# A change to a kernel

A Trainium2 kernel in raw Bass. Each change is traced through the code before it is run; then its result is given, and at the end why.

## The inputs

From the reference program:

~~~python
D_MODEL = 1024
BATCH = 1
SEQ = 512
DEPTH = 2
DEC_BATCH = 8
DEC_SEQ = 4
PAST_LEN = 2048
PAGE_SIZE = 128
SSM_GROUP = 16
N_GROUPS = D_MODEL // SSM_GROUP
SSM_STATE = 64
HEAD_DIM = 64
N_HEADS = D_MODEL // HEAD_DIM
N_KV_HEADS = 4
Q_PER_KV = N_HEADS // N_KV_HEADS
WINDOW = 128
NUM_BUCKETS = 32
MAX_DISTANCE = 128
D_FF = ((8 * D_MODEL // 3 + 127) // 128) * 128
CONV_WIDTH = 3
PLE_DIM = 256
N_A_LAYERS = DEPTH // 2
N_B_LAYERS = DEPTH - N_A_LAYERS
EPS = 1e-6
kernel_name = 'yoco_s5_swa_sink_convffn_step'
~~~

The reference program's inputs, by name, type and shape:

~~~text
x_prompt: float32 [1, 512, 1024]
x_sample: float32 [8, 4, 1024]
state_ssm_re: float32 [1, 8, 64, 64]
state_ssm_im: float32 [1, 8, 64, 64]
state_ffn_conv: float32 [2, 8, 2, 5632]
cache_k_win: float32 [8, 128, 4, 64]
cache_v_win: float32 [8, 128, 4, 64]
p_prompt: float32 [2, 1, 512, 256]
p_sample: float32 [2, 8, 4, 256]
g_mix: float32 [2, 1024]
g_ffn: float32 [2, 1024]
g_ple: float32 [2, 1024]
ssm_lam_re: float32 [1, 64, 64]
ssm_lam_im: float32 [1, 64, 64]
ssm_log_dt: float32 [1, 64]
ssm_b_re: float32 [1, 64, 64, 16]
ssm_b_im: float32 [1, 64, 64, 16]
ssm_c_re: float32 [1, 64, 16, 64]
ssm_c_im: float32 [1, 64, 16, 64]
ssm_d: float32 [1, 1024]
w_glu: float32 [1, 1024, 2048]
b_glu: float32 [1, 2048]
g_kv: float32 [1024]
w_k: float32 [1024, 256]
w_v: float32 [1024, 256]
k_norm: float32 [64]
w_q: float32 [1, 1024, 1024]
q_norm: float32 [1, 64]
sinks: float32 [1, 16]
w_o: float32 [1, 1024, 1024]
rel_bias: float32 [32, 16]
w_up: float32 [2, 1024, 5632]
conv_w: float32 [2, 3, 5632]
conv_b: float32 [2, 5632]
w_down: float32 [2, 2816, 1024]
w_ple_in: float32 [2, 256, 1024]
w_ple_gate: float32 [2, 1024, 1024]
~~~

## The kernel

This version passes the check below. Parts that the changes do not touch are left out, as marked.

~~~python
import math
from contextlib import ExitStack
import numpy as np
import concourse.bass as bass
from concourse import mybir
F32 = mybir.dt.float32
F32R = mybir.dt.float32r
I32 = mybir.dt.int32
ALU = mybir.AluOpType
ACT = mybir.ActivationFunctionType
AX_X = mybir.AxisListType.X
P = 128
D = 1024
KC = D // P
SEQ = 512
NSEQ = 8
STEPS = 4
NTOK = SEQ + NSEQ * STEPS
HT = NTOK // 2
HP = SEQ // 2
HS_ = HT - HP
NBLK = SEQ // STEPS
# ... lines 23 to 25 left out
PAIRS = 32
# ... lines 27 to 34 left out
KVH = 4
RQ = 4
HD = 64
# ... lines 38 to 51 left out
V_GMIX, V_GFFN, V_GPLE, V_GKV, V_D, V_BGLU, V_KN, V_QN, V_N = 0, 16, 32, 48, 56, 64, 80, 81, 82
# ... lines 53 to 76 left out
class Chain:
    def __init__(self, eng, sem):
        self.eng, self.sem, self.base, self.k, self.i, self.per = eng, sem, 0, 0, None, 0
    def link(self, ins):
        self.k += 1
        ins.then_inc(self.sem, 1)
        at = self.base + self.k
        self.eng.wait_ge(self.sem, at if self.i is None else self.i * self.per + at)
# ... lines 85 to 91 left out
def build(nc, x_prompt, x_sample, state_ssm_re, state_ssm_im, state_ffn_conv, cache_k_win, cache_v_win,
# ... lines 93 to 97 left out
    with ExitStack() as ctx:
# ... lines 99 to 118 left out
        def sem(name):
            name, _ = shared(name)
            if name not in sems:
                sems[name] = ctx.enter_context(nc.semaphore(name))
            return sems[name]
        def before(name):
            return shared(name)[1]
# ... lines 126 to 128 left out
        class Region:
            def __init__(self, at):
                self.at = at
            def __call__(self, name, shape, dt=F32):
                t = nc.alloc_sbuf_tensor_at(name, shape, dt, offset=self.at)
                self.at += (int(np.prod(shape[1:])) * 4 + 31) // 32 * 32
                assert self.at <= base + room - 32, (name, self.at - base - room)
                return t
        perm = Region(base)
        H = perm("H", [P, KC, NTOK])
        n_at = perm.at
        NH = perm("NH", [P, KC, NTOK], F32R)
        nl_at = perm.at
        NL = perm("NL", [P, KC, NTOK], F32R)
        RAW = perm("RAW", [P, 2, SLOT, P])
        SPL = perm("SPL", [P, 2, 2, SLOT, P], F32R)
        WK = perm("WK", [P, 4, WKW])
# ... lines 146 to 149 left out
        VEC = perm("VEC", [P, V_N])
# ... lines 151 to 154 left out
        SQ = WK[:, 0, 0:NTOK]
# ... lines 156 to 168 left out
        xs_at = ph1.at
        BT = ph1("BT", [P, FQ, 2, P])
        PBD = ph1("PBD", [P, FQ, 2, 4, 32])
# ... lines 172 to 175 left out
        xs_room = ph1.at
        UZ = ph1("UZ", [P, 2, FQ, NCOL])
        V = ph1("V", [P, 2, FQ, NBLK])
        T2 = ph1("T2", [P, 2, FQ, NBLK])
        HSV = ph1("HSV", [P, 2, 2, FQ, NCOL])
        T1 = WK[:, 2:4, :].rearrange("p a b -> p (a b)")[:, 0:2 * FQ * NBLK]
        ZT = WK[:, 1, 0:NTOK]
        XS = nc.alloc_sbuf_tensor_at("XS", [P, 5, D], F32, offset=xs_at)
        stg = Region(max(xs_room, xs_at + 5 * D * 4))
# ... lines 185 to 189 left out
        BC = stg("BC", [P, 2, PAIRS, CG])
        TAB = stg("TAB", [P, 2, 512])
        TE = stg("TE", [P, 2, 512])
        LD2 = stg("LD2", [2, PAIRS])
        SEL = stg("SEL", [2, P])
        ff = Region(perm.at)
        AH = ff("AH", [P, FC, NTOK], F32R)
        AL = ff("AL", [P, FC, NTOK], F32R)
        PTH = ff("PTH", [P, 2, NTOK], F32R)
        PTL = ff("PTL", [P, 2, NTOK], F32R)
        CT = ff("CT", [P, 2 * FC, 18])
# ... lines 201 to 244 stand in the diff
        def acc(u):
            return ACC[:, 2 * u:2 * u + 2, 0:HT]
        def halves(row):
            return row.rearrange("p (h t) -> p h t", h=2)
        UPB = ((ACC[:, 0:2, :], ACC[:, 2:4, :]), (SS[:, 0:2, :], MI[:, 0:2, :]))
        def up_acc(s, u):
            return UPB[s][u][:, :, 0:HT]
        def up_conv(s, u):
            return UPB[s][u].rearrange("p b n -> p (b n)")[:, 0:CONV]
        order = [("glu", 16), ("up0", 44), ("down0", 16), ("ple0", 8), ("kv", 4), ("q", 8), ("wo", 8),
                 ("up1", 44), ("down1", 16), ("ple1", 8)]
        first, at_ = {}, 0
        for name, n in order:
            first[name] = at_
            at_ += n
        def strip_of(name, n):
            return n + first[name]
        flat = bias_rows.rearrange("h a n -> h (a n)")
        def window(h0, h1, t0, rows, cols):
            at0 = 127 - t0
            v = flat[h0:h1, at0:at0 + rows * (BW - 1)].rearrange("h (t s) -> h t s", s=BW - 1)
# ... lines 266 to 270 left out
        def _(sp):
# ... lines 272 to 290 left out
            sp.dma_start(VECS[V_GKV:V_GKV + 8, :], g_kv.rearrange("(c p) -> c p", p=P)).then_inc(sem("vec_in"), 16)
# ... lines 292 to 307 left out
            def stream(name, parts):
                def turn(i, free):
                    for u in range(2):
# ... lines 311 to 313 left out
                        for dst, src in todo:
                            sp.dma_start(dst, src).then_inc(LOAD[u], 64 // len(todo))
# ... lines 316 to 346 left out
            for s in range(8):
                p2, r = s // 4, s % 4
                sp.wait_ge(sem("split_done"), strip_of("q", s) - 1)
                for a in range(2):
                    sp.dma_start(RAW[:, s % 2, 0:KC, HD * a:HD * a + HD],
                                 columns(w_q[0], (8 * p2 + 4 * a + r) * HD, HD)).then_inc(LOAD[s % 2], 32)
                if s == 0:
                    sp.wait_ge(sem("rows_out"), 16)
                for k in range(KVH):
                    sp.dma_start(SBT[16 * s:16 * s + 16, k, :], window(RQ * k, RQ * k + RQ, 0, STEPS, WIN + STEPS)).then_inc(sem("sbt_in"), 16)
            sp.wait_ge(sem("tok_done"), 6)
            sp.dma_start(k_win_p[0].rearrange("s k d -> s (k d)"), KTP[:]).then_inc(sem("kv_out"), 16)
            sp.dma_start(v_win_p[0].rearrange("s k d -> s (k d)"), VTOK[:, 3, :]).then_inc(sem("kv_out"), 16)
            for src, cache, out in ((0, cache_k_win, k_win_s), (1, cache_v_win, v_win_s)):
                sp.dma_start(out[:, 0:WIN - STEPS].rearrange("b s k d -> b s (k d)"),
                             cache[:, STEPS:WIN].rearrange("b s k d -> b s (k d)")).then_inc(sem("kv_out"), 16)
                for b in range(NSEQ):
                    sp.dma_start(out[b, WIN - STEPS:WIN].rearrange("s k d -> s (k d)"),
                                 KVS[STEPS * b:STEPS * b + STEPS, src, :]).then_inc(sem("kv_out"), 16)
# ... lines 366 to 373 left out
        def _(pool):
# ... lines 375 to 426 left out
            def split(name, i, u, kt, count):
# ... lines 428 to 430 left out
                if count:
                    pool.wait_ge(sem("strip_done"), n - 1)
# ... lines 433 to 445 left out
        def _(pe):
# ... lines 447 to 453 left out
            mm(SS[:, 0, 64:96], SEL[:], LD2[:], start=True, stop=True).then_inc(sem("lam_turned"), 1)
# ... lines 455 to 470 left out
            turn(SS[:, 1, 0:V_N], VECS[:], V_N).then_inc(sem("vec_made"), 1)
# ... lines 472 to 481 left out
            def sumsq(name, m, start=False, stop=False, row=SQ):
                pe.wait_ge(sem(name + "_sq"), m + 1 + before(name + "_sq"))
                for h in range(2):
                    last = mm(SS[:, h, 0:HT], ONES[:], row[:, HT * h:HT * h + HT], start=start, stop=stop)
                last.then_inc(sem(name + "_summed"), 1)
            def total(name):
                pe.wait_ge(sem(name + "_summed"), KC + before(name + "_summed"))
# ... lines 489 to 507 left out
            def inputs(f):
# ... lines 509 to 513 left out
                for q in range(FQ):
                    rows = slice(32 * q, 32 * q + 32)
# ... lines 516 to 521 left out
                pe.wait_ge(sem("uz_in%d" % (f % 2)), 16 * FQ * STEPS * (f // 2 + 1))
# ... lines 523 to 527 left out
            def outputs(f):
# ... lines 529 to 537 left out
                for i in range(STEPS):
# ... lines 539 to 541 left out
                    for r in range(2):
                        for q in range(FQ):
                            rows = slice(32 * q, 32 * q + 32)
# ... lines 545 to 560 left out
            def product(u, out, kt, k0, xh, xl, start, stop, w0=0, ready=None):
                for k in range(kt):
                    if ready:
                        pe.wait_ge(sem(ready), k0 + k + 1 + before(ready))
                    for n, (w, x) in enumerate(((0, xh), (0, xl), (1, xh))):
                        for h in range(2):
                            last = mm(out[:, h, :], SPL[:, u, w, w0 + k, :], x[:, k0 + k, HT * h:HT * h + HT],
                                      start=start and k == 0 and n == 0, stop=stop and k == kt - 1 and n == 2)
                return last
            def strip(name, i, u, per=2):
                pe.wait_ge(sem("split_done"), i * per + (strip_of(name, u) + 1))
            def glu(i, ready=None, free=True, between=(None, None)):
                for u in range(2):
# ... lines 574 to 578 left out
                    product(u, acc(u), KC, 0, NH, NL, True, True, ready=ready if u == 0 else None).then_inc(sem("strip_done"), 1)
# ... lines 580 to 606 left out
            glu(KC - 1, between=(turn_past, turn_ple))
            def up(l):
                name, norm = "up%d" % l, "n%d" % (1 + 3 * l)
# ... lines 610 to 616 stand in the diff
                pe.wait_ge(sem(norm + "_root"), 1 + before(norm + "_root"))
                one(1, 1, 0)
                pe.wait_ge(sem("p_done%d" % l), 1 + before("p_done%d" % l))
# ... lines 620 to 626 left out
            def down(l):
                name, norm, upn = "down%d" % l, "n%d" % (2 + 3 * l), "up%d" % l
# ... lines 629 to 637 left out
                def one(i, v, first=False, start=False, groups=((), ())):
                    for u in range(2):
                        pe.wait_ge(sem("split_done"), i * 4 + (strip_of(name, 2 * v + u) + 1))
                        if u == 0 and not start:
                            pe.wait_ge(sem(norm + "_h"), i * 2 + (v - 1) + before(norm + "_h"))
                        last = product(u, acc(v), SLOT, SLOT * u, AH, AL, u == 0, u == 1,
                                       ready=upn + "_low" if first else None)
                        last.then_inc(sem("strip_done"), 1)
# ... lines 646 to 655 left out
            def ple(l):
                name, norm = "ple%d" % l, "n%d" % (3 + 3 * l)
                def one(i, u, ready=None, start=False):
                    strip(name, i, u)
                    if not start:
                        pe.wait_ge(sem(norm + "_h"), i * 2 + (u - 1) + before(norm + "_h"))
                    product(u, acc(u), KC, 0, NH, NL, True, True, ready=ready)
                    if ready:
                        total("n%d" % (2 + 3 * l))
                        pe.wait_ge(sem("ct_done%d" % l), FC // 2 + before("ct_done%d" % l))
# ... lines 666 to 672 stand in the diff
                    pe.wait_ge(sem("n6_h"), m + 1 + before("n6_h"))
                    if not first:
                        pe.wait_ge(sem("y_done"), m)
                    for b in range(4):
                        at_ = HT * (b // 2) + P * (b % 2)
                        last = turn(SS[:, u, P * b:P * b + P], (SQ, TT[:])[u][:, at_:at_ + P], P)
# ... lines 679 to 690 left out
                    for m in range(KC):
                        last = turn(ACC[0:32, m // 4, P * (m % 4):P * (m % 4) + P], HSMP[:, m, :], P)
                    last.then_inc(sem("y_turned"), 1)
# ... lines 694 to 700 stand in the diff
                    last = mm(SS[:, h, 0:HT], BONES[:], SQ[:, HT * h:HT * h + HT], start=True, stop=True)
                last.then_inc(sem("head_summed"), 1)
            def turn_tokens():
                pe.wait_ge(sem("head_done"), 2)
                for b in range(4):
                    if b >= 2:
                        pe.wait_ge(sem("tok_done"), b - 1)
                    for c in range(2):
                        last = turn(MI[:, b % 2, P * c:P * c + P],
                                    VT[:, c, HT * (b // 2) + P * (b % 2):HT * (b // 2) + P * (b % 2) + P], P)
# ... lines 711 to 716 left out
                for c in range(2):
                    turn(MI[0:32, 1, P * c:P * c + P], KN[:, c, SEQ:NTOK], P)
                    last = turn(MI[0:32, 1, 256 + P * c:256 + P * c + P], VTS[:, c, :], P)
                last.then_inc(sem("tok_made"), 1)
            for s in range(4):
# ... lines 722 to 728 stand in the diff
                if s in (1, 2):
                    head_sums(s - 1)
# ... lines 731 to 737 stand in the diff
                if s == 2:
                    turn_tokens()
            head_sums(KC + 1)
            groups = [(kv, n) for kv in range(KVH) for n in range(4)]
            NG = len(groups)
            S = ACC[:].rearrange("p (g a) (b n) -> p g (a b) n", g=2, b=2)
            def scores(g):
                kv, n = groups[g]
                p2, r0 = kv // 2, HD * (kv % 2)
                rows = slice(r0, r0 + HD)
                if g >= 2:
                    pe.wait_ge(sem("att_max"), 4 * (g - 1))
                tok = HT * (n // 2) + P * (n % 2)
                for r in range(RQ):
                    k0 = P if n == 0 else 0
                    last = mm(S[:, g % 2, r, k0:256], QN[rows, 4 * p2 + r, tok:tok + P],
                              KN[rows, p2, P * (n - 1) + k0:P * (n + 1)], start=True, stop=True, skip_group_check=True)
                last.then_inc(sem("att_scored"), 1)
            def turn_probs(g):
# ... lines 757 to 760 left out
                for kb in range(1 if n == 0 else 0, 2):
                    for r in range(RQ):
                        last = turn(MI[:, kb, P * r:P * r + P], PB[:, g % 2, r, P * kb:P * kb + P], P)
                last.then_inc(sem("att_turned"), 1)
            def values(g):
                kv, n = groups[g]
                rows = slice(HD * (kv % 2), HD * (kv % 2) + HD)
                pe.wait_ge(sem("att_pt"), g + 1)
                if g >= 2:
                    pe.wait_ge(sem("att_taken"), g - 1)
# ... lines 771 to 774 left out
                last.then_inc(sem("att_out"), 1)
# ... lines 776 to 798 left out
            for kv in (0, 2, 1, 3):
                p2 = kv // 2
                rows = slice(HD * (kv % 2), HD * (kv % 2) + HD)
# ... lines 802 to 817 left out
            for kv in range(KVH):
# ... lines 819 to 822 left out
            for kv in range(KVH):
# ... lines 824 to 827 left out
            pe.wait_ge(sem("att_taken"), NG - 1)
            pe.wait_ge(sem("vc_in"), 16)
            for kv in range(KVH):
                rows = slice(HD * (kv % 2), HD * (kv % 2) + HD)
                mm(SS[rows, 0, P * kv:P * kv + P], KVS[0:32, 1, HD * kv:HD * kv + HD], PTR[0:32, 0, 1, P * kv:P * kv + P],
                   start=True, stop=False, skip_group_check=True)
                for b in range(NSEQ):
                    c0 = P * kv + 16 * b
                    last = mm(SS[rows, 0, c0:c0 + 16], VCS[:, b, HD * kv:HD * kv + HD], PTR[:, 0, 0, c0:c0 + 16],
                              start=False, stop=True, skip_group_check=True)
            last.then_inc(sem("att_out"), 1)
            def wo(i, u, start=False):
# ... lines 840 to 846 stand in the diff
            wo(0, 1, True)
            with pe.Fori(1, KC // 2 - 1) as i:
                wo(i, 0)
                wo(i, 1)
            turn_past(1)
            wo(KC // 2 - 1, 0)
            turn_ple(1)
            wo(KC // 2 - 1, 1)
# ... lines 855 to 858 left out
        def _(act):
            chain = Chain(act, sem("act_chain"))
            A = nc.scalar.activation
            def copy(out, in_, **kw):
                return A(out, in_, ACT.Copy, **kw)
            def store(dst, src):
                act.dma_start(dst, src).then_inc(sem("out"), 16)
                outs[0] += 16
            def square(name, m, src, first=False):
                act.wait_ge(sem(name + "_h"), m + 1 + before(name + "_h"))
# ... lines 869 to 874 stand in the diff
                else:
                    act.wait_ge(sem(name + "_total"), 1 + before(name + "_total"))
                A(halves(RSTD[:]), SS[:, :, 0:HT], ACT.Sqrt, bias=EPSB[:], scale=1.0 / D).then_inc(sem(name + "_root"), 1)
            def high(name, of, g0, dst):
                with act.Fori(0, KC) as i:
                    act.wait_ge(sem(of + "_h"), i + 1 + before(of + "_h"))
                    A(dst[:, i, :], H[:, i, :], ACT.Copy, scale=VEC[:, bass.ds(i + g0, 1)]).then_inc(sem(name + "_high"), 1)
            for r in range(2):
                act.wait_ge(sem("c_made"), r + 1)
                copy(CAC[:, 0, r].rearrange("p q c -> p (q c)"), ACC[:, 2 + r, :]).then_inc(sem("c_turned"), 1)
            for m in range(KC):
                act.wait_ge(sem("x_made"), m + 1)
                copy(halves(H[:, m, :])[:, :, 0:HP], MI[:, m % 2, :].rearrange("p (h t) -> p h t", h=2)).then_inc(sem("x_turned"), 1)
            act.wait_ge(sem("x_made"), KC + 1)
            copy(H[:].rearrange("p m (h t) -> p m h t", h=2)[:, :, :, HP:HT],
# ... lines 890 to 892 left out
            copy(VEC[:], SS[:, 1, 0:V_N]).then_inc(sem("vec_done"), 1)
            act.wait_ge(sem("cp_made"), 1)
            copy(CP[:].rearrange("p l v c -> p (l v c)"), ACC[:, 1, 0:352]).then_inc(sem("vec_done"), 1)
            act.wait_ge(sem("st_made"), 1)
            for r in range(2):
                copy(H0[:, r].rearrange("p b (h q) -> p h b q", h=2),
                     MI[:, r, 0:256].rearrange("p (h b q) -> p h b q", h=2, b=NSEQ)).then_inc(sem("h0_done"), 1)
            for m in range(KC):
                if m >= 2:
                    act.wait_ge(sem("n0_summed"), m - 1 + before("n0_summed"))
                A(WK[:, m % 2, 0:NTOK], H[:, m, :], ACT.Square).then_inc(sem("n0_sq"), 1)
            act.wait_ge(sem("ones_set"), 1)
            root("n0")
            def expand_b(f):
                src = PC[:, f, 0:512].rearrange("p (x c) -> p x c", c=CG)
                dst = PBD[:].rearrange("p q r j (a c) -> p (q r j) a c", a=2)
                copy(dst[0:64, :, 0], src[0:64])
                copy(dst[64:128, :, 1], src[64:128]).then_inc(sem("pbd_ready"), 1)
# ... lines 911 to 923 left out
            def gelu(f):
# ... lines 925 to 930 left out
                copy(NH[:, f, :], ZT).then_inc(sem("z_high"), 1)
            for f in range(KC):
# ... lines 933 to 945 left out
                for q in range(FQ):
                    rows = slice(32 * q, 32 * q + 32)
# ... lines 948 to 971 left out
            copy(VSO[:].rearrange("p r h n -> p (r h n)"), MI[:, 0, :]).then_inc(sem("fs_out"), 1)
# ... lines 973 to 986 left out
            def gate(i):
                act.wait_ge(sem("strip_done"), i * 2 + 1)
                act.wait_ge(sem("glu_taken1"), i)
                A(halves(SG), acc(0), ACT.Sigmoid, bias=VEC[:, bass.ds(i + (V_BGLU + KC), 1)]).then_inc(sem("glu_taken0"), 1)
            act.wait_ge(sem("strip_done"), 1)
            act.wait_ge(sem("z_split"), KC)
            A(halves(SG), acc(0), ACT.Sigmoid, bias=VEC[:, V_BGLU + KC:V_BGLU + KC + 1]).then_inc(sem("glu_taken0"), 1)
# ... lines 994 to 996 left out
            copy(RBR[:], MI[0:16, 0, 0:BW]).then_inc(sem("rb_done"), 1)
# ... lines 998 to 1015 left out
            act.wait_ge(sem("strip_done"), 2 * KC)
            high("n1", "n1", V_GFFN, NH)
            square("n1", KC - 1, H[:, KC - 1, :])
            def up(l):
                name, n0, norm = "up%d" % l, first["up%d" % l], "n%d" % (1 + 3 * l)
# ... lines 1021 to 1024 left out
                def taps(i, s_, u):
# ... lines 1026 to 1028 left out
                    copy(up_conv(s_, u), E[:, 2:2 + CONV], scale=CP[:, l, 3, bass.ds(ch, 1)]).then_inc(sem(name + "_newest"), 1)
                    copy(CT[:, ch, :].rearrange("p (j s) -> p j s", s=2),
                         E[:, TAIL0:TAIL0 + 54].rearrange("p (j s) -> p j s", s=6)[:, :, 0:2]).then_inc(sem(name + "_tail"), 1)
                def body(i, s_, end=False):
                    taps(i, s_, 0)
                    act.wait_ge(sem(name + "_cg"), i + 1 + before(name + "_cg"))
                    A(WK[:, 2, 0:CONV], up_conv(s_, 0), ACT.Silu, bias=CP[:, l, 0, bass.ds(i, 1)]).then_inc(sem(name + "_silu"), 1)
# ... lines 1036 to 1039 left out
                    copy(halves(AH[:, i, :]), up_acc(s_, 0)).then_inc(sem(name + "_high"), 1)
# ... lines 1041 to 1049 left out
            def down(l):
                norm, g0 = "n%d" % (2 + 3 * l), V_GPLE + KC * l
                def take_last(g):
# ... lines 1053 to 1057 left out
                    copy(CTO[:, b, :], MI[0:18, b, :]).then_inc(sem("ct_done%d" % l), 1)
# ... lines 1059 to 1062 left out
                def high_square(m):
                    act.wait_ge(sem(norm + "_h"), m + 1 + before(norm + "_h"))
                    act.wait_ge(sem(norm + "_summed"), m + before(norm + "_summed"))
                    gain = VEC[:, g0 + m:g0 + m + 1] if isinstance(m, int) else VEC[:, bass.ds(m + g0, 1)]
                    A(NH[:, m, :], H[:, m, :], ACT.Copy, scale=gain).then_inc(sem(norm + "_high"), 1)
                    A(SQ, H[:, m, :], ACT.Square).then_inc(sem(norm + "_sq"), 1)
# ... lines 1069 to 1073 left out
                high_square(1)
                for g in range(8, FC // 2):
                    take_last(g)
                with act.Fori(2, KC) as i:
                    high_square(i)
                for b in range(2):
                    act.wait_ge(sem("ct_out%d" % b), 32 * ((FC // 2 + 1 - b) // 2) * (l + 1))
            def ple(l):
                name, norm, nxt, n0 = "ple%d" % l, "n%d" % (2 + 3 * l), "n%d" % (3 + 3 * l), first["ple%d" % l]
                root(norm)
# ... lines 1084 to 1087 left out
                def sig(m, u):
                    A(SG, GATE, ACT.Sigmoid).then_inc(sem(name + "_sig"), 1)
                one(0, True)
                def take_result(m, u):
                    act.wait_ge(sem("y_turned"), m + 1)
                    cols = slice(P * m, P * m + P) if isinstance(m, int) else bass.ds(m * P, P)
                    copy(YS[:, :, cols], SS[:, u, :].rearrange("p (b n) -> p b n", b=4)).then_inc(sem("y_done"), 1)
                def send(i):
                    act.wait_ge(sem("y_done"), i * 2 + 2)
                    cols = slice(2 * P * i, 2 * P * i + 2 * P) if isinstance(i, int) else bass.ds(i * 2 * P, 2 * P)
# ... lines 1098 to 1104 stand in the diff
                    take_result(0, 0)
# ... lines 1106 to 1112 stand in the diff
                            take_result(i * 2 + (u - 1), 1 - u)
# ... lines 1114 to 1122 stand in the diff
            act.wait_ge(sem("rows_out"), 16)
            up(0)
            down(0)
            for t in range(0, P, COPIES):
                act.dma_start(BIAS[t:t + COPIES], window(0, 16, t, COPIES, 256).rearrange("h t s -> t h s")).then_inc(sem("bias_in"), 16)
            act.dma_start(BM[:], consts[:, C_BM:C_BM + 32 + RQ]).then_inc(sem("snk_in"), 16)
            with nc.allow_non_contiguous_dma(reason="a few small vectors"):
                act.dma_start(SNK[:], sinks.to_broadcast([P, 16])).then_inc(sem("snk_in"), 16)
# ... lines 1131 to 1137 stand in the diff
                    act.wait_ge(sem("head_summed"), n)
                A(SQ, src, ACT.Square).then_inc(sem("head_sq"), 1)
            def head_root(n):
# ... lines 1141 to 1143 left out
                A(halves(SG), SS[:, :, 0:HT], ACT.Sqrt, bias=EPSB[:], scale=1.0 / HD).then_inc(sem("head_root"), 1)
            for s in range(12):
# ... lines 1146 to 1153 left out
                if s == 6:
                    for b in range(4):
                        act.wait_ge(sem("tok_made"), b + 1)
                        copy(VTOK[:, b, :], MI[:, b % 2, 0:256]).then_inc(sem("tok_done"), 1)
                    act.wait_ge(sem("tok_made"), 5)
                    copy(KTP[:], MI[:, 0, 0:256]).then_inc(sem("tok_done"), 1)
                    act.wait_ge(sem("tok_made"), 6)
                    copy(KVS[:].rearrange("p a n -> p (a n)"), MI[0:32, 1, :]).then_inc(sem("tok_done"), 1)
# ... lines 1162 to 1165 left out
            def exps(g, w0, w):
                act.wait_ge(sem("att_neg"), g + 1)
                for r in range(4):
                    A(PB[:, g % 2, r, w0:w], PB[:, g % 2, r, w0:w], ACT.Exp, bias=SM[:, g % 2, 1, r:r + 1],
                      accum_out=SM[:, g % 2, 2, r:r + 1])
                A(SM[:, g % 2, 3, :], SM[:, g % 2, 3, :], ACT.Exp).then_inc(sem("att_exp"), 1)
            def take_turned(g):
                act.wait_ge(sem("att_turned"), g + 1)
                if g >= 2:
                    act.wait_ge(sem("att_out"), g - 1)
                kb = 1 if g % 4 == 0 else 0
                copy(PTR[:, g % 2, kb:2, :], MI[:, kb:2, :]).then_inc(sem("att_pt"), 1)
            def take_out(g):
                kv, n = g // 4, g % 4
# ... lines 1180 to 1186 stand in the diff
                    exps(g, P if g % 4 == 0 else 0, 256)
                if 1 <= g <= NG:
                    take_turned(g - 1)
                if g >= 2:
                    take_out(g - 2)
            for g in range(4):
                act.wait_ge(sem("kct_made"), g + 1)
                copy(KCT[:, g // 2, 4 * (g % 2):4 * (g % 2) + 4, :].rearrange("p b n -> p (b n)"), MI[:, g % 2, :]).then_inc(sem("kct_done"), 1)
            act.wait_ge(sem("smp_scored"), 1)
            act.wait_ge(sem("att_out"), NG)
            copy(PTR[:, 0, 0, :], MI[:, 0, :])
            copy(PTR[0:32, 0, 1, :], MI[0:32, 1, :]).then_inc(sem("smp_copied"), 1)
            exps(NG, 0, 160)
            act.wait_ge(sem("att_turned"), NG + 1)
            copy(PTR[:, 0, 0, :], MI[:, 0, :])
            copy(PTR[0:32, 0, 1, :], MI[0:32, 1, :]).then_inc(sem("att_pt"), 1)
            act.wait_ge(sem("att_out"), NG + 1)
# ... lines 1204 to 1224 stand in the diff
            act.wait_ge(sem("y_turned"), KC + 1)
            copy(YSS[:].rearrange("p (a n) -> p a n", a=2), ACC[0:32, 0:2, :]).then_inc(sem("y_done"), 1)
            act.wait_ge(sem("y_done"), KC + 1)
# ... lines 1228 to 1231 left out
        def _(dve):
# ... lines 1233 to 1239 left out
            M_, A_, S_ = ALU.mult, ALU.add, ALU.subtract
# ... lines 1241 to 1244 left out
            link(cp(PR[:, LR:LR + 2, :].rearrange("p a q -> p (a q)"), SS[:, 0, 0:64]))
            cp(pr(X0), SS[:, 0, 64:96]).then_inc(sem("lam_taken"), 1)
# ... lines 1247 to 1405 left out
            def rest(f):
                dve.wait_ge(sem("z_high"), f + 1)
                T(NL[:, f, :], ZT, NH[:, f, :].bitcast(F32), S_).then_inc(sem("z_split"), 1)
# ... lines 1409 to 1425 left out
            def glu(i):
                dve.wait_ge(sem("strip_done"), i * 2 + 2)
                dve.wait_ge(sem("glu_taken0"), i + 1)
                bias = VEC[:, V_BGLU + i:V_BGLU + i + 1] if isinstance(i, int) else VEC[:, bass.ds(i + V_BGLU, 1)]
                STT(halves(NEW), acc(1), bias, halves(SG), A_, M_).then_inc(sem("glu_taken1"), 1)
                dve.wait_ge(sem("glu_taken1"), i + 1)
                T(H[:, i, :], H[:, i, :], NEW, A_).then_inc(sem("n1_h"), 1)
                dve.wait_ge(sem("n1_h"), i + 1 + before("n1_h"))
            def take_small(l):
                dve.wait_ge(sem("cs_done%d" % l), 1 + before("cs_done%d" % l))
                for c in range(2):
                    last = T(halves(PTL[:, c, :])[:, :, HP:HT], MI[:, c, 16 * FC:16 * FC + 32].rearrange("p (h t) -> p h t", h=2),
                             halves(PTH[:, c, :])[:, :, HP:HT].bitcast(F32), S_)
                last.then_inc(sem("cs_low%d" % l), 1)
                dve.wait_ge(sem("p_high%d" % l), 1 + before("p_high%d" % l))
                for c in range(2):
                    last = T(halves(PTL[:, c, :])[:, :, 0:HP], MI[:, c, :].rearrange("p (h t) -> p h t", h=2),
                             halves(PTH[:, c, :])[:, :, 0:HP].bitcast(F32), S_)
                last.then_inc(sem("p_done%d" % l), 1)
            def add_squares(name, m):
                dve.wait_ge(sem(name + "_sq"), m + 1 + before(name + "_sq"))
                T(SQS[:], SQS[:], SQ, A_).then_inc(sem(name + "_summed"), 1)
                dve.wait_ge(sem(name + "_summed"), m + 1 + before(name + "_summed"))
# ... lines 1449 to 1454 left out
            def low(name, m, g0, hi, lo):
                dve.wait_ge(sem(name + "_high"), m + 1 + before(name + "_high"))
                gain = VEC[:, g0 + m:g0 + m + 1] if isinstance(m, int) else VEC[:, bass.ds(m + g0, 1)]
                STT(lo[:, m, :], H[:, m, :], gain, hi[:, m, :].bitcast(F32), M_, S_).then_inc(sem(name + "_split"), 1)
            def lows(name, g0, hi, lo):
                with dve.Fori(0, KC) as i:
                    low(name, i, g0, hi, lo)
# ... lines 1462 to 1468 stand in the diff
                    link(nc.vector.memset(WK[:, u, 0:2], 0.0))
                n0 = first[name]
                def conv(i, s_, u):
                    E, C, a = WK[:, u, :], up_conv(s_, u), up_acc(s_, u)
                    what, ch = name + ("_gate", "_val")[u], i + FC * u
                    dve.wait_ge(sem("strip_done"), i * 2 + (n0 + u + 1))
                    T(E[:, 2:2 + SEQ].rearrange("p (h t) -> p h t", h=2), a[:, :, 0:HP], halves(RSTD[:])[:, :, 0:HP], M_)
                    T(E[:, 2 + SEQ:EXT].rearrange("p (h b s) -> p h b s", h=2, s=6)[:, :, :, 2:6],
                      a[:, :, HP:HT].rearrange("p h (b t) -> p h b t", t=STEPS),
                      halves(RSTD[:])[:, :, HP:HT].rearrange("p h (b t) -> p h b t", t=STEPS), M_).then_inc(sem(what), 1)
                    dve.wait_ge(sem(name + "_newest"), i * 2 + u + 1 + before(name + "_newest"))
                    STT(C, E[:, 1:1 + CONV], CP[:, l, 2, bass.ds(ch, 1)], C, M_, A_).then_inc(sem(name + "_tap"), 1)
                    dve.wait_ge(sem(name + "_tap"), i * 2 + u + 1 + before(name + "_tap"))
                    STT(C, E[:, 0:CONV], CP[:, l, 1, bass.ds(ch, 1)], C, M_, A_).then_inc(sem(name + ("_cg", "_cv")[u]), 1)
                def body(i, s_):
# ... lines 1484 to 1487 left out
                    S, C, out, bias = WK[:, 2, :], up_conv(s_, 1), up_acc(s_, 0), CP[:, l, 0, bass.ds(i + FC, 1)]
                    STT(out[:, :, 0:HP], C[:, 0:SEQ].rearrange("p (h t) -> p h t", h=2), bias,
                        S[:, 0:SEQ].rearrange("p (h t) -> p h t", h=2), A_, M_)
                    def smp(x):
                        return x.rearrange("p (h b s) -> p h b s", h=2, s=6)[:, :, :, 0:STEPS]
                    STT(out[:, :, HP:HT].rearrange("p h (b t) -> p h b t", t=STEPS), smp(up_conv2(s_)), bias,
                        smp(S[:, 2 + SEQ:EXT]), A_, M_).then_inc(sem(name + "_prod"), 1)
                    dve.wait_ge(sem(name + "_high"), i + 1 + before(name + "_high"))
                    T(halves(AL[:, i, :]), out, halves(AH[:, i, :]).bitcast(F32), S_).then_inc(sem(name + "_low"), 1)
# ... lines 1497 to 1502 left out
            def add_chunks(stage, norm, per, g0=None):
                def two(i):
                    for u in range(2):
                        dve.wait_ge(sem("strip_done"), i * (2 * per) + (first[stage] + per * (u + 1)))
                        T(halves(H[:, i * 2 + u, :]), acc(u), halves(H[:, i * 2 + u, :]), A_).then_inc(sem(norm + "_h"), 1)
                        if g0 is not None:
                            dve.wait_ge(sem(norm + "_h"), i * 2 + (u + 1) + before(norm + "_h"))
                            low(norm, i * 2 + u, g0, NH, NL)
                        if not (stage == "wo" and isinstance(i, int) and u == 1):
                            add_squares(norm, i * 2 + u)
                link(nc.vector.memset(SQS[:], 0.0))
                with dve.Fori(0, KC // 2 - 1) as i:
                    two(i)
                if stage == "wo":
                    take_small(1)
                two(KC // 2 - 1)
            def ple(l):
                name, norm, nxt = "ple%d" % l, "n%d" % (2 + 3 * l), "n%d" % (3 + 3 * l)
                n0 = first[name]
                reciprocal_root(norm)
                def one(i, u):
                    m = i * 2 + u
                    dve.wait_ge(sem("strip_done"), m + (n0 + 1))
                    T(halves(GATE), acc(u), halves(RSTD[:]), M_).then_inc(sem(name + "_raw"), 1)
                    dve.wait_ge(sem(name + "_sig"), m + 1 + before(name + "_sig"))
                    T(halves(NEW), MI[:, :, 0:HT], halves(SG), M_).then_inc(sem(name + "_in"), 1)
                    dve.wait_ge(sem(name + "_in"), m + 1 + before(name + "_in"))
                    if l == 0:
                        T(H[:, m, :], H[:, m, :], NEW, A_).then_inc(sem(nxt + "_h"), 1)
                    else:
                        T((SQ, TT[:])[u], H[:, m, :], NEW, A_)
                        T(HSMP[:, m, :].rearrange("p (h t) -> p h t", h=2), halves(H[:, m, :])[:, :, HP:HT],
                          halves(NEW)[:, :, HP:HT], A_).then_inc(sem(nxt + "_h"), 1)
                    dve.wait_ge(sem(nxt + "_h"), m + 1 + before(nxt + "_h"))
                if l == 0:
                    link(nc.vector.memset(SQS[:], 0.0))
                with dve.Fori(0, KC // 2 - 1) as i:
# ... lines 1540 to 1554 stand in the diff
            def head(n):
                dve.wait_ge(sem("head_root"), n + 1)
                link(nc.vector.reciprocal(SG, SG))
                row, g = (KN[:, n, :], V_KN) if n < 2 else (QN[:, n - 2, :], V_QN)
                STT(row, row, VEC[:, g:g + 1], SG, M_, M_).then_inc(sem("head_done"), 1)
            for s in range(12):
                dve.wait_ge(sem("strip_done"), first["kv"] + s + 1)
                if s == 0:
                    dve.wait_ge(sem("out"), outs_mid[0])
                a, rs = acc(s % 2), halves(RSTD[:])
                if s < 2:
                    T(KN[:, s, 0:SEQ].rearrange("p (h t) -> p h t", h=2), a[:, :, 0:HP], rs[:, :, 0:HP], M_)
                    last = T(KN[:, s, SEQ:NTOK].rearrange("p (h t) -> p h t", h=2), a[:, :, HP:HT], rs[:, :, HP:HT], M_)
                elif s < 4:
                    T(halves(VT[:, s - 2, :]), a, rs, M_)
                    last = T(VTS[:, s - 2, :].rearrange("p (h t) -> p h t", h=2), a[:, :, HP:HT], rs[:, :, HP:HT], M_)
                else:
# ... lines 1572 to 1578 stand in the diff
            NG = 16
            dve.wait_ge(sem("bias_in"), 16 * (P // COPIES))
            dve.wait_ge(sem("sbt_in"), 16 * NSEQ * KVH)
            dve.wait_ge(sem("snk_in"), 32)
            link(cp(SBI[:, :, 0:P], SBT[:, :, 0:P]))
            link(T(SBI[:, :, P:160].rearrange("p k (b t) -> p k b t", t=STEPS),
                   SBT[:, :, P:P + STEPS].unsqueeze(2).to_broadcast([P, KVH, NSEQ, STEPS]),
                   BM[:, 0:32].rearrange("p (b t) -> p b t", t=STEPS).unsqueeze(1).to_broadcast([P, KVH, NSEQ, STEPS]), A_))
            snk = PB[:, 0, 0, 0:16]
            link(T(snk.rearrange("p (k r) -> p k r", r=RQ), SNK[:].rearrange("p (k r) -> p k r", r=RQ),
                   BM[:, 32:32 + RQ].unsqueeze(1).to_broadcast([P, KVH, RQ]), M_))
            link(nc.vector.tensor_reduce(SNKS[:], snk.rearrange("p (k r) -> p k r", r=RQ), AX_X, A_))
            S = ACC[:].rearrange("p (g a) (b n) -> p g (a b) n", g=2, b=2)
            def maxima(g, w0, w, bias, sink):
# ... lines 1593 to 1596 left out
                for r in range(4):
                    nc.vector.tensor_tensor_reduce(out=PB[:, g % 2, r, w0:w], in0=S[:, g % 2, r, w0:w], in1=bias(r), scale=1.0,
# ... lines 1599 to 1603 left out
            def scale(g, w0, w):
# ... lines 1605 to 1609 left out
                    last = TS(PB[:, g % 2, r, w0:w], PB[:, g % 2, r, w0:w], m[:, 5, r:r + 1], None, M_)
                last.then_inc(sem("att_probs"), 1)
            def rest(g):
                kv, n = g // 4, g % 4
# ... lines 1614 to 1621 stand in the diff
                if g < NG:
                    kv = g // 4
                    w0 = P if g % 4 == 0 else 0
                    maxima(g, w0, 256, lambda r: BIAS[:, 4 * kv + r, w0:256], SNK[:, 4 * kv:4 * kv + 4])
                if 1 <= g <= NG:
                    scale(g - 1, P if (g - 1) % 4 == 0 else 0, 256)
# ... lines 1628 to 1630 left out
            scale(NG, 0, 160)
            dve.wait_ge(sem("att_high"), NG + 1)
            for kv in range(KVH):
# ... lines 1634 to 1644 stand in the diff
_INS = ['x_prompt', 'x_sample', 'state_ssm_re', 'state_ssm_im', 'state_ffn_conv', 'cache_k_win', 'cache_v_win',
        'p_prompt', 'p_sample', 'g_mix', 'g_ffn', 'g_ple', 'ssm_lam_re', 'ssm_lam_im', 'ssm_log_dt', 'ssm_b_re',
        'ssm_b_im', 'ssm_c_re', 'ssm_c_im', 'ssm_d', 'w_glu', 'b_glu', 'g_kv', 'w_k', 'w_v', 'k_norm', 'w_q',
        'q_norm', 'sinks', 'w_o', 'rel_bias', 'w_up', 'conv_w', 'conv_b', 'w_down', 'w_ple_in', 'w_ple_gate']
_OUTS = [(1, SEQ, D), (NSEQ, STEPS, D), (1, 1, 64, 64), (1, 1, 64, 64), (1, NSEQ, 64, 64), (1, NSEQ, 64, 64),
         (2, 1, 2, 2 * FF), (2, NSEQ, 2, 2 * FF), (1, WIN, KVH, HD), (1, WIN, KVH, HD), (NSEQ, WIN, KVH, HD),
         (NSEQ, WIN, KVH, HD)]
# ... lines 1652 to 1666 left out
~~~

## The check

Each version is built for the chip and then run in the instruction-level simulator with its race detector on. The run must end, and the outputs must be finite and agree with the reference within bounds. A version can fail by a data race, a semaphore race, a deadlock, NaN or inf, wrong values, a read of memory that it has not written, or a refusal by the build. The simulator fills memory that was never written with NaN and refuses most reads of bytes that still belong to an earlier tile. The race detector takes semaphore waits and drains, with what follows from them, as order. Queue order serves between TensorE's matmuls and transposes, except in the row-tile case below; on another engine it does not order a compute instruction's write after an earlier compute instruction's read, whatever the distance. It also counts as data races, when nothing orders them, two engines on one PSUM bank and 32-partition quadrant, reads included; two matmuls from different row tiles of one tiling mode into one bank and quadrant; and two Pool instructions in which different Q7 cores both read or both write the same 16 partitions, the cores being counted from each operand's start partition. A wait on an engine's compute instruction covers its earlier compute instructions. Most reads of SBUF or PSUM bytes last written under another tensor's name are refused, padding included.

## Change 1, to the kernel above

~~~diff
--- before.py
+++ after.py
@@ -201,44 +201,44 @@
         CSP = CT[:, :, 0:2 * NSEQ]
         TT = ff("TT", [P, NTOK])
         SQS = TT
-        fst = Region(perm.at)
+        fst = Region(perm.at + 2 * KC * NTOK * 4)
         CST = fst("CST", [16, 2 * FF])
         yst = Region(perm.at)
         YS = yst("YS", [P, 4, D])
         YSS = yst("YSS", [32, D])
         HSMP = yst("HSMP", [P, KC, 32])
-        FSO = nc.alloc_sbuf_tensor_at("FSO", [PAIRS, 2, P], F32, offset=xs_at)
-        VSO = nc.alloc_sbuf_tensor_at("VSO", [P, 2, 2, P], F32, offset=xs_at + 1024)
+        FSO = nc.alloc_sbuf_tensor_at("FSO", [PAIRS, 2, P], F32, offset=xs_at + 8192)
+        VSO = nc.alloc_sbuf_tensor_at("VSO", [P, 2, 2, P], F32, offset=xs_at + 8192 + 1024)
+        assert fst.at <= xs_at + 8192
         fst.at += 32
         PST = fst("PST", [P, 5, PLE])
         RBR = fst("RBR", [16, BW])
         RB = fst("RB", [NBUCK + 1, 16])
         OHB = fst("OHB", [NBUCK + 1, BW])
-        assert fst.at <= perm.at + 2 * PAIRS * NBLK * 4
         at = Region(perm.at)
-        QN = at("QN", [P, KC, NTOK])
+        XQH = at("XQH", [P, KC, NTOK], F32R)
+        XQL = at("XQL", [P, KC, NTOK], F32R)
+        BIAS = at("BIAS", [P, 16, 256])
+        VCS = at("VCS", [P, NSEQ, KVH * HD])
+        BM = at("BM", [P, 32 + RQ])
+        SNK = at("SNK", [P, 16])
         KN = at("KN", [P, 2, NTOK])
         VT = at("VT", [P, 2, NTOK])
         VTOK = at("VTOK", [P, 4, KVH * HD])
         KVS = at("KVS", [2 * NSEQ * 2, 2, KVH * HD])
         KTP = at("KTP", [P, KVH * HD])
         KCT = at("KCT", [P, 2, NSEQ, WIN])
-        VCS = at("VCS", [P, NSEQ, KVH * HD])
-        BM = at("BM", [P, 32 + RQ])
-        SNK = at("SNK", [P, 16])
         SNKS = at("SNKS", [P, KVH])
         SBT = at("SBT", [P, KVH, WIN + STEPS])
         SBI = at("SBI", [P, KVH, 160])
-        BIAS = at("BIAS", [P, 16, 256])
         VTS = at("VTS", [P, 2, 32])
         SM = at("SM", [P, 2, 6, 4])
-        ux = Region(at.at)
-        XQH = ux("XQH", [P, KC, NTOK], F32R)
-        XQL = ux("XQL", [P, KC, NTOK], F32R)
-        ug = Region(at.at)
+        QN = at("QN", [P, KC, NTOK])
+        ug = Region(n_at)
         PB = ug("PB", [P, 2, 4, 256])
         KCS = ug("KCS", [P, NSEQ, KVH * HD])
         PTR = ug("PTR", [P, 2, 2, 512])
+        assert ug.at <= nl_at + KC * NTOK * 4
         ACC = ctx.enter_context(nc.psum_tensor("ACC", [P, 4, 512], F32))
         SS = ctx.enter_context(nc.psum_tensor("SS", [P, 2, 512], F32))
         MI = ctx.enter_context(nc.psum_tensor("MI", [P, 2, 512], F32))
@@ -610,7 +610,7 @@
                 def one(i, s_, u, ready=None):
                     strip(name, i, u)
                     return product(u, up_acc(s_, u), KC, 0, NH, NL, True, True, ready=ready).then_inc(sem("strip_done"), 1)
-                pe.wait_ge(sem(norm + "_h"), KC + before(norm + "_h"))
+                pe.wait_ge(sem(norm + "_h"), KC - 1 + before(norm + "_h"))
                 one(0, 0, 0, norm + "_split")
                 total(norm)
                 one(0, 0, 1)
@@ -666,7 +666,7 @@
                     else:
                         pe.wait_ge(sem(name + "_in"), i * 2 + u + before(name + "_in"))
                     product(u, MI[:, :, 0:HT], 2, 0, PTH, PTL, True, True, w0=KC).then_inc(sem("strip_done"), 1)
-                pe.wait_ge(sem("n%d_h" % (2 + 3 * l)), KC + before("n%d_h" % (2 + 3 * l)))
+                pe.wait_ge(sem("n%d_h" % (2 + 3 * l)), KC - 1 + before("n%d_h" % (2 + 3 * l)))
                 one(0, 0, "n%d_split" % (2 + 3 * l), True)
                 one(0, 1, None, True)
                 def turn_result(m, u, first=False):
@@ -694,7 +694,7 @@
             up(0)
             down(0)
             ple(0)
-            pe.wait_ge(sem("n3_h"), KC + before("n3_h"))
+            pe.wait_ge(sem("n3_h"), KC - 1 + before("n3_h"))
             def head_sums(n):
                 pe.wait_ge(sem("head_sq"), n + 1)
                 for h in range(2):
@@ -722,7 +722,7 @@
                 pe.wait_ge(sem("split_done"), strip_of("kv", s) + 1)
                 if s >= 2:
                     pe.wait_ge(sem("kvq_taken"), s - 1)
-                product(s % 2, acc(s % 2), KC, 0, NH, NL, True, True,
+                product(s % 2, acc(s % 2), KC, 0, XQH, XQL, True, True,
                         ready="n3_split" if s == 0 else None).then_inc(sem("strip_done"), 1)
                 if s == 0:
                     total("n3")
@@ -731,7 +731,7 @@
             for s in range(KC):
                 pe.wait_ge(sem("split_done"), strip_of("q", s) + 1)
                 pe.wait_ge(sem("kvq_taken"), s + 3)
-                product(s % 2, acc(s % 2), KC, 0, XQH, XQL, True, True,
+                product(s % 2, acc(s % 2), KC, 0, NH, NL, True, True,
                         ready="xq_split" if s == 0 else None).then_inc(sem("strip_done"), 1)
                 if s >= 1:
                     head_sums(s + 1)
@@ -840,7 +840,7 @@
                 strip("wo", i, u)
                 if not start:
                     pe.wait_ge(sem("n4_h"), i * 2 + (u - 1) + before("n4_h"))
-                product(u, acc(u), KC, 0, NH, NL, True, True).then_inc(sem("strip_done"), 1)
+                product(u, acc(u), KC, 0, XQH, XQL, True, True).then_inc(sem("strip_done"), 1)
             pe.wait_ge(sem("att_taken"), NG + 1)
             pe.wait_ge(sem("att_max"), 4 * (NG + 1))
             wo(0, 0, True)
@@ -869,6 +869,13 @@
                 if not first:
                     act.wait_ge(sem(name + "_summed"), m + before(name + "_summed"))
                 A(SQ, src, ACT.Square).then_inc(sem(name + "_sq"), 1)
+            def high_square(name, m, g0, dst, first=False):
+                act.wait_ge(sem(name + "_h"), m + 1 + before(name + "_h"))
+                if not first:
+                    act.wait_ge(sem(name + "_summed"), m + before(name + "_summed"))
+                gain = VEC[:, g0 + m:g0 + m + 1] if isinstance(m, int) else VEC[:, bass.ds(m + g0, 1)]
+                A(dst[:, m, :], H[:, m, :], ACT.Copy, scale=gain).then_inc(sem(name + "_high"), 1)
+                A(SQ, H[:, m, :], ACT.Square).then_inc(sem(name + "_sq"), 1)
             def root(name):
                 if name == "n0":
                     act.wait_ge(sem("n0_summed"), KC)
@@ -1098,7 +1105,7 @@
                     act.dma_start(y_prompt[0].rearrange("(b p) n -> p b n", p=P)[:, :, cols], YS[:, :, cols]).then_inc(sem("y_out"), 16)
                 sig(0, 0)
                 if l == 0:
-                    square(nxt, 0, H[:, 0, :], True)
+                    high_square(nxt, 0, V_GKV, XQH, True)
                 one(1)
                 sig(1, 1)
                 if l == 1:
@@ -1106,7 +1113,7 @@
                 with act.Fori(1, KC // 2) as i:
                     for u in range(2):
                         if l == 0:
-                            square(nxt, i * 2 + (u - 1), H[:, i * 2 + (u - 1), :])
+                            high_square(nxt, i * 2 + (u - 1), V_GKV, XQH)
                         one(i * 2 + u)
                         sig(i * 2 + u, u)
                         if l == 1:
@@ -1114,9 +1121,7 @@
                             if u == 0:
                                 send(i - 1)
                 if l == 0:
-                    act.wait_ge(sem("strip_done"), n0 + KC)
-                    high("n3", "n3", V_GKV, NH)
-                    square(nxt, KC - 1, H[:, KC - 1, :])
+                    high_square(nxt, KC - 1, V_GKV, XQH)
                 else:
                     take_result(KC - 1, 1)
                     send(KC // 2 - 1)
@@ -1131,7 +1136,8 @@
             act.dma_start(VCS[:], cache_v_win.rearrange("b s k d -> s b (k d)")).then_inc(sem("vc_in"), 16)
             ple(0)
             root("n3")
-            high("xq", "n3", V_GMIX + KC, XQH)
+            act.wait_ge(sem("strip_done"), first["kv"])
+            high("xq", "n3", V_GMIX + KC, NH)
             def head_square(n):
                 src = KN[:, n, :] if n < 2 else QN[:, n - 2, :]
                 if n:
@@ -1180,7 +1186,7 @@
                 rows = slice(HD * (kv % 2), HD * (kv % 2) + HD)
                 tok = HT * (n // 2) + P * (n % 2)
                 act.wait_ge(sem("att_out"), g + 1)
-                copy(NH[rows, 4 * (kv // 2):4 * (kv // 2) + 4, tok:tok + P],
+                copy(XQH[rows, 4 * (kv // 2):4 * (kv // 2) + 4, tok:tok + P],
                      SS[rows, g % 2, :].rearrange("p (r t) -> p r t", r=4)).then_inc(sem("att_high"), 1)
             for g in range(NG + 2):
                 if g < NG:
@@ -1204,21 +1210,19 @@
             for kv in range(KVH):
                 rows = slice(HD * (kv % 2), HD * (kv % 2) + HD)
                 for h in range(2):
-                    last = copy(NH[rows, 4 * (kv // 2):4 * (kv // 2) + 4, HT * h + HP:HT * h + HT].rearrange("p r (b t) -> p r b t", t=STEPS),
+                    last = copy(XQH[rows, 4 * (kv // 2):4 * (kv // 2) + 4, HT * h + HP:HT * h + HT].rearrange("p r (b t) -> p r b t", t=STEPS),
                                 SS[rows, 0, P * kv + 64 * h:P * kv + 64 * h + 64].rearrange("p (b r t) -> p r b t", b=4, r=4))
             last.then_inc(sem("att_high"), 1)
             act.wait_ge(sem("att_out"), NG + 1)
             act.wait_ge(sem("out"), outs[0])
             act.wait_ge(sem("kv_out"), 16 * (2 + 2 * (1 + NSEQ)))
             load_ffn(1)
-            square("n4", 0, H[:, 0, :], True)
+            high_square("n4", 0, V_GFFN + KC, NH, True)
             with act.Fori(1, KC - 2) as i:
-                square("n4", i, H[:, i, :])
+                high_square("n4", i, V_GFFN + KC, NH)
             take_small(1)
-            square("n4", KC - 2, H[:, KC - 2, :])
-            act.wait_ge(sem("strip_done"), first["up1"])
-            high("n4", "n4", V_GFFN + KC, NH)
-            square("n4", KC - 1, H[:, KC - 1, :])
+            for m in (KC - 2, KC - 1):
+                high_square("n4", m, V_GFFN + KC, NH)
             up(1)
             down(1)
             ple(1)
@@ -1462,7 +1466,8 @@
             def up(l):
                 name = "up%d" % l
                 norm = "n%d" % (1 + 3 * l)
-                lows(norm, V_GFFN + KC * l, NH, NL)
+                if l == 0:
+                    lows(norm, V_GFFN, NH, NL)
                 add_squares(norm, KC - 1)
                 reciprocal_root(norm)
                 for u in range(2):
@@ -1540,15 +1545,18 @@
                     for u in range(2):
                         one(i, u)
                         if l == 0:
+                            low(nxt, i * 2 + u, V_GKV, XQH, XQL)
                             add_squares(nxt, i * 2 + u)
                 one(KC // 2 - 1, 0)
                 if l == 0:
+                    low(nxt, KC - 2, V_GKV, XQH, XQL)
                     add_squares(nxt, KC - 2)
                 one(KC // 2 - 1, 1)
+                if l == 0:
+                    low(nxt, KC - 1, V_GKV, XQH, XQL)
             up(0)
             add_chunks("down0", "n2", 2, V_GPLE)
             ple(0)
-            lows("n3", V_GKV, NH, NL)
             add_squares("n3", KC - 1)
             reciprocal_root("n3")
             link(TS(VEC[:, V_QN:V_QN + 1], VEC[:, V_QN:V_QN + 1], HD ** -0.5, None, M_))
@@ -1572,7 +1580,7 @@
                     last = T(halves(QN[:, s - 4, :]), a, rs, M_)
                 last.then_inc(sem("kvq_taken"), 1)
                 if s == 1:
-                    lows("xq", V_GMIX + KC, XQH, XQL)
+                    lows("xq", V_GMIX + KC, NH, NL)
                 n = s if s < 2 else s - 2
                 if (s < 2 or s >= 4) and n >= 1:
                     head(n - 1)
@@ -1614,8 +1622,8 @@
                 rows = slice(HD * (kv % 2), HD * (kv % 2) + HD)
                 tok = HT * (n // 2) + P * (n % 2)
                 dve.wait_ge(sem("att_high"), g + 1)
-                T(NL[rows, 4 * (kv // 2):4 * (kv // 2) + 4, tok:tok + P], SS[rows, g % 2, :].rearrange("p (r t) -> p r t", r=4),
-                  NH[rows, 4 * (kv // 2):4 * (kv // 2) + 4, tok:tok + P].bitcast(F32), S_).then_inc(sem("att_taken"), 1)
+                T(XQL[rows, 4 * (kv // 2):4 * (kv // 2) + 4, tok:tok + P], SS[rows, g % 2, :].rearrange("p (r t) -> p r t", r=4),
+                  XQH[rows, 4 * (kv // 2):4 * (kv // 2) + 4, tok:tok + P].bitcast(F32), S_).then_inc(sem("att_taken"), 1)
             for g in range(NG + 3):
                 if g == 1:
                     head(9)
@@ -1634,11 +1642,11 @@
                 rows = slice(HD * (kv % 2), HD * (kv % 2) + HD)
                 for h in range(2):
                     dst = (slice(4 * (kv // 2), 4 * (kv // 2) + 4), slice(HT * h + HP, HT * h + HT))
-                    last = T(NL[rows, dst[0], dst[1]].rearrange("p r (b t) -> p r b t", t=STEPS),
+                    last = T(XQL[rows, dst[0], dst[1]].rearrange("p r (b t) -> p r b t", t=STEPS),
                              SS[rows, 0, P * kv + 64 * h:P * kv + 64 * h + 64].rearrange("p (b r t) -> p r b t", b=4, r=4),
-                             NH[rows, dst[0], dst[1]].bitcast(F32).rearrange("p r (b t) -> p r b t", t=STEPS), S_)
+                             XQH[rows, dst[0], dst[1]].bitcast(F32).rearrange("p r (b t) -> p r b t", t=STEPS), S_)
             last.then_inc(sem("att_taken"), 1)
-            add_chunks("wo", "n4", 1)
+            add_chunks("wo", "n4", 1, V_GFFN + KC)
             up(1)
             add_chunks("down1", "n5", 2, V_GPLE + KC)
             ple(1)
~~~

### Trace

1. Hunks in order.
- Layout: `fst` moves up by 2*8*544*4 = 34816 B. FSO and VSO move to `xs_at + 8192`. An assert is swapped. XQH/XQL go to `perm.at`, QN goes to the end of `at`, and `ug` (PB, KCS, PTR) goes over NH/NL.
- PE: waits on `n1_h`/`n4_h`, `n2_h`/`n5_h` and `n3_h` drop from KC to KC-1. kv reads XQH/XQL, q reads NH/NL, and wo reads XQH/XQL.
- ACT: a new `high_square` is used for n3 into XQH and for n4 into NH. xq goes into NH behind `strip_done`. Attention output goes to XQH.
- DVE: `low` per chunk for n3 and n4, `lows` kept only for n1 and xq, attention remainder into XQL.

2. Offsets from `perm.at`: XQH 0, XQL 17408, BIAS 34816, VCS 51200, BM 59392, SNK 59552, KN 59616, VT 63968, VTOK 68320, KVS 72416, KTP 74464, KCT 75488, SNKS 83680, SBT 83712, SBI 85824, VTS 88384, SM 88640, QN 88832 to 106240. In `ff`: AH 0 to 47872, AL to 95744, PTH to 100096, PTL to 104448, CT to 107616, TT to 109792. QN stops below TT, which is SQS. QN takes the bytes the old XQL held. `ug` is 8192*3 = 24576, under 34816, so its assert holds.

3. Are XQH/XQL written over AH while down(0) still reads it? ACT writes XQH[0] after `n3_h` reaches 1. DVE raises that after the first ple strip's `strip_done`. The Trainium skill states that matmuls complete in program order, so down's reads are over. XQL follows `n3_high` and is covered the same way.

4. BIAS and VCS DMAs land on AH/AL before `ple(0)`. ACT's down loop runs `high_square` up to m = 7, waiting `n2_h` 8, which comes after down's last strip. The reads are finished.

5. PE waits of KC-1. For up(1), `up_acc(0,0)` is ACC banks 0 and 1. Their last reader is the DVE add for m = 6, the seventh `n4_h`, which is 7. Banks 2 and 3 come with `one(0, 0, 1)`, after all eight `n4_split`, hence after m = 7. For ple, `acc(0)` is last read at m = 6, and `acc(1)` is written after eight splits and `total`. For kv, `acc(0)` was read by ple m = 6, and s = 1 follows eight `n3_split`.

6. up(0) differs: glu's `acc(0)` is read by the Sigmoid of i = 7, which `n1_h` 7 does not cover. Does the first matmul overtake it? `product` waits `n1_split` 1 before k = 0. DVE issues `lows` for n1 after glu(7), which waited `glu_taken0` 8. That wait closes it.

7. n3 loop by hand. m = 0: DVE raises `n3_h` to 1; ACT `high_square` writes XQH[0] and SQ; DVE `low` waits `n3_high` 1, then `add_squares` waits `n3_sq` 1. Middle, m = 3: ACT waits `n3_h` 4 and `n3_summed` 3, and DVE has given both. Last, m = 7: ACT waits `n3_h` 8 and `n3_summed` 7; DVE does `low` 7, and `add_squares("n3", KC - 1)` follows. ACT issues each square where the old one stood, so no cycle appears. Counts stay at eight per name.

8. n4 loop. DVE does m = 0 to 5, `take_small(1)`, then 6 and 7. ACT does 0, then 1 to 5, `take_small(1)`, then 6 and 7. PE's `turn_past(1)` precedes wo strip 6 and `turn_ple(1)` precedes strip 7. Strip 7 waits `n4_h` 6, already raised at m = 5. `add_squares` for m = 7 is skipped in the `wo` stage and comes in up(1). The orders agree.

9. NH is written by n4 over PB, KCS and PTR. `n4_h` 1 requires wo's first strip, which PE issues after `att_taken` NG+1 and all its reads of PB, KCS and PTR. ACT and DVE use of PB reaches PE through `att_exp` and `att_probs`. Ordered.

10. The xq write into NH waits `strip_done` at `first["kv"]`, so ple(0)'s reads of NH are complete. NL follows at s = 1, after two kv strips. q waits `xq_split`. PB is first touched after all twelve strips. Where KCS is loaded is left out; its position inside the xq buffer is the old one, so a wait protecting xq still protects it.

11. Attention output replaces XQH/XQL after kv's products. All rows, tokens and eight chunks are covered by the same slices as before, so wo reads written bytes under the right name. The gain columns V_GFFN + 8 to V_GFFN + 15 lie in VEC.

12. `load_ffn(1)`: CST occupies 34816 to 57344, over BIAS and VCS, and clear of XQH/XQL, which wo still reads. PST at 57376 to 62496 covers VCS, BM, SNK and KN. ACT waits `att_out` NG+1 first, which follows the sample scores, values and maxima. `kv_out` covers the cache outputs. Then up(1) writes AH/AL over CST only after PE's turns. Closed.

13. QN over PTH, PTL and CT: PE's ple(0) products and CT turns precede kv's `strip_done`. Layer 1's small copies write there after attention, when QN's last reads are done.

14. Layer 0's staging. CST ends at 57344, and the assert demands `xs_at` at least 49152 above `perm.at`. BT and PBD (4096 each if FQ is 4) lie below FSO's new place. PST begins at 57376, and RBR, RB and OHB follow, so they may meet FSO/VSO (3072 B) if `xs_at` is near its minimum. The old assert kept all of `fst` in the first 32768 bytes. The tensors before `xs_at`, the first `load_ffn` and its waits are left out, so neither overlap nor race can be shown.

15. Weighing: no fault follows from the printed lines. The riskiest new access printed is PE's early start on ACC in up, closed by the `n1_split` wait before the first matmul in up(0) and by the wait for `n4_h` 7 in up(1). The unseen staging order of step 14 holds the remaining risk, and it would show as a data race. The forecast is a pass.

Verdict before the run: it passes the check (chance of passing: 69 in 100).

### Result

The version passed the check. It also gave the right result on a Trainium2 chip.

## Why change 1 passed

A near version failed with a data race:

~~~text
RaceCondition: Single-core race (core 0)
WRITE(CST_99) without proper synchronization with prior op WRITE(XQH_109) which is Activation instruction #700, but this WRITE is only synchronized with Activation instructions through #699. The current op is SDMA packets on HWDGE queue of Activation (qActDynamicHW) engines 0,1,2,3,4,5,6,7,8,9,10,11,12,13,14,15 (#46 on engine 0).
Prior Instruction I-8502 : ACT Activation wait:S[att_out]>=17 out=[dt.float32r@XQH_109_set+256:[[4352, 64], [544, 4], [1, 16]]] in=[dt.float32@SS_set:[[1024, 64], [4, 4], [16, 4], [1, 4]], 0, 1, 0] func=ActivationFunctionType.Copy 
[cut]
~~~

From that version to this one:

~~~diff
--- before.py
+++ after.py
@@ -202,5 +202,5 @@
         TT = ff("TT", [P, NTOK])
         SQS = TT
-        fst = Region(perm.at)
+        fst = Region(perm.at + 2 * KC * NTOK * 4)
         CST = fst("CST", [16, 2 * FF])
         yst = Region(perm.at)
@@ -208,6 +208,7 @@
         YSS = yst("YSS", [32, D])
         HSMP = yst("HSMP", [P, KC, 32])
-        FSO = nc.alloc_sbuf_tensor_at("FSO", [PAIRS, 2, P], F32, offset=xs_at)
-        VSO = nc.alloc_sbuf_tensor_at("VSO", [P, 2, 2, P], F32, offset=xs_at + 1024)
+        FSO = nc.alloc_sbuf_tensor_at("FSO", [PAIRS, 2, P], F32, offset=xs_at + 8192)
+        VSO = nc.alloc_sbuf_tensor_at("VSO", [P, 2, 2, P], F32, offset=xs_at + 8192 + 1024)
+        assert fst.at <= xs_at + 8192
         fst.at += 32
         PST = fst("PST", [P, 5, PLE])
@@ -215,5 +216,4 @@
         RB = fst("RB", [NBUCK + 1, 16])
         OHB = fst("OHB", [NBUCK + 1, BW])
-        assert fst.at <= perm.at + 2 * PAIRS * NBLK * 4
         at = Region(perm.at)
         XQH = at("XQH", [P, KC, NTOK], F32R)
@@ -872,7 +872,9 @@
             def high_square(name, m, g0, dst, first=False):
                 act.wait_ge(sem(name + "_h"), m + 1 + before(name + "_h"))
+                if not first:
+                    act.wait_ge(sem(name + "_summed"), m + before(name + "_summed"))
                 gain = VEC[:, g0 + m:g0 + m + 1] if isinstance(m, int) else VEC[:, bass.ds(m + g0, 1)]
                 A(dst[:, m, :], H[:, m, :], ACT.Copy, scale=gain).then_inc(sem(name + "_high"), 1)
-                square(name, m, H[:, m, :], first)
+                A(SQ, H[:, m, :], ACT.Square).then_inc(sem(name + "_sq"), 1)
             def root(name):
                 if name == "n0":
~~~

The easiest break was `load_ffn(1)`, whose DMA into CST is issued from ACT just after the sample attention copies. Those copies now write XQH, at `perm.at` to `perm.at` + 17408, and `wo` then reads it. The line that keeps this right is `fst = Region(perm.at + 2 * KC * NTOK * 4)`. The offset is 2*8*544*4 = 34816, the end of XQL, so CST lies at 34816 to 57344, over BIAS and VCS.

The near version had `fst = Region(perm.at)`. CST then covered 0 to 22528 on 16 partitions, which is all of XQH and 5120 B of XQL. The message names WRITE(CST_99) against the Activation Copy into XQH_109, element +256, waiting `att_out` >= 17. That is the sample copy at `HT * h + HP` with h = 0. The DMA was synchronized with Activation only through #699, and the copy is #700. `act.wait_ge(sem("att_out"), NG + 1)` waits on PE, not on that copy, and the message shows that issuing the DMA later from ACT did not order it.

Before the change these copies wrote NH, outside CST. FSO and VSO move to `xs_at + 8192`, and the new assert keeps CST's end at or below them. Hoisting the `_summed` wait in `high_square` is not tied to this message; its separate effect is not run.

The trace in hindsight. The forecast was right. Step 12 decided it: "CST occupies 34816 to 57344" and is "clear of XQH/XQL". That is the property the near version lacked; the step spoke of `wo`'s reads, while the run met ACT's own write first. Step 15 ranked PE's early start on ACC as the riskiest access and did not list this one. The offsets of steps 2, 12 and 14 recount correctly. Step 10 on KCS and step 14 on the layer 0 staging rested on left-out lines; the pass settles for the checker, and the chip's right result supports, that no fault came from them.

To carry over. When a buffer moves into space that a later staging DMA also uses, compare the byte ranges, and check that the DMA's waits cover the issuing engine's own last writes there as well as other engines' reads.
